# A change to a kernel

A Trainium2 kernel in raw Bass. Each change is traced through the code before it is run; then its result is given, and at the end why.

## The inputs

From the reference program:

~~~python
D_MODEL = 1024
BATCH = 1
SEQ = 2048
DEPTH = 1
DEC_BATCH = 1
DEC_SEQ = 32
PAST_LEN = 4096
CHUNK = 64
HEAD_DIM = 64
N_HEADS = 8
N_KV_HEADS = 2
GROUP = N_HEADS // N_KV_HEADS
ATTN_WIDTH = N_HEADS * HEAD_DIM
KV_WIDTH = N_KV_HEADS * HEAD_DIM
CONV_WIDTH = D_MODEL // 2
MIX_WIDTH = ATTN_WIDTH + CONV_WIDTH
IN_COLS = ATTN_WIDTH + 2 * KV_WIDTH + 2 * CONV_WIDTH
WINDOW = 128
WINDOW_CHUNKS = WINDOW // CHUNK
ROT_DIM = HEAD_DIM // 4
ROPE_THETA = 500000.0
ATTN_SCALE = HEAD_DIM ** -0.5
CONV_K = 31
FFN_CONV_K = 3
D_FF = 2816
PLE_DIM = 256
LN_EPS = 1e-5
DEEPNORM_ALPHA = (2.0 * DEPTH) ** 0.25
DEEPNORM_BETA = (8.0 * DEPTH) ** -0.25
kernel_name = 'hybrid_streaming_conformer_swa_step'
_drawn_inputs = setup_inputs
def setup_inputs(seed: int = 0) -> dict:
    key = jax.random.key(seed)
    ks = jax.random.split(key, 26)
    def nrm(k, shape, scale):
        return jax.random.normal(k, shape, jnp.float32) * scale
    return {
        'x_prompt': nrm(ks[0], (BATCH, SEQ, D_MODEL), 1.0),
        'x_sample': nrm(ks[1], (DEC_BATCH, DEC_SEQ, D_MODEL), 1.0),
        'p_prompt': nrm(ks[2], (DEPTH, BATCH, SEQ, PLE_DIM), 1.0),
        'p_sample': nrm(ks[3], (DEPTH, DEC_BATCH, DEC_SEQ, PLE_DIM), 1.0),
        'cache_attn_k': nrm(ks[4], (DEPTH, DEC_BATCH, WINDOW, N_KV_HEADS, HEAD_DIM), 1.0),
        'cache_attn_v': nrm(ks[5], (DEPTH, DEC_BATCH, WINDOW, N_KV_HEADS, HEAD_DIM), 1.0),
        'state_conv': nrm(ks[6], (DEPTH, DEC_BATCH, CONV_K - 1, CONV_WIDTH), 0.5),
        'state_ffn_conv': nrm(ks[7], (DEPTH, DEC_BATCH, FFN_CONV_K - 1, 2 * D_FF), 1.0),
        'w_in': nrm(ks[8], (DEPTH, D_MODEL, IN_COLS), D_MODEL ** -0.5),
        'attn_sinks': nrm(ks[9], (DEPTH, N_HEADS), 0.5),
        'conv_dw_w': nrm(ks[10], (DEPTH, CONV_K, CONV_WIDTH), CONV_K ** -0.5),
        'conv_dw_b': nrm(ks[11], (DEPTH, CONV_WIDTH), 0.02),
        'conv_ln_g': 1.0 + nrm(ks[12], (DEPTH, CONV_WIDTH), 0.02),
        'conv_ln_b': nrm(ks[13], (DEPTH, CONV_WIDTH), 0.02),
        'w_out': nrm(ks[14], (DEPTH, MIX_WIDTH, D_MODEL), MIX_WIDTH ** -0.5 * DEEPNORM_BETA),
        'ln1_g': 1.0 + nrm(ks[15], (DEPTH, D_MODEL), 0.02),
        'ln1_b': nrm(ks[16], (DEPTH, D_MODEL), 0.02),
        'w_up': nrm(ks[17], (DEPTH, D_MODEL, 2 * D_FF), D_MODEL ** -0.5),
        'ffn_dw_w': nrm(ks[18], (DEPTH, FFN_CONV_K, 2 * D_FF), FFN_CONV_K ** -0.5),
        'ffn_dw_b': nrm(ks[19], (DEPTH, 2 * D_FF), 0.02),
        'w_down': nrm(ks[20], (DEPTH, D_FF, D_MODEL), D_FF ** -0.5 * DEEPNORM_BETA),
        'ln2_g': 1.0 + nrm(ks[21], (DEPTH, D_MODEL), 0.02),
        'ln2_b': nrm(ks[22], (DEPTH, D_MODEL), 0.02),
        'w_pe': nrm(ks[23], (DEPTH, PLE_DIM, D_MODEL), PLE_DIM ** -0.5 * DEEPNORM_BETA),
        'w_pg': nrm(ks[24], (DEPTH, D_MODEL, D_MODEL), D_MODEL ** -0.5),
        'b_pg': nrm(ks[25], (DEPTH, D_MODEL), 0.02),
    }
def setup_inputs(seed=0):
    import zlib
    import numpy as np
    out = dict(_drawn_inputs(seed))
    spreads = {}
    factors = {'attn_sinks': 32.859,
     'conv_dw_b': 6.604,
     'conv_ln_g': 21.598,
     'conv_ln_b': 21.584,
     'ln1_g': 2.805,
     'ln1_b': 2.827,
     'ffn_dw_b': 7.32,
     'ln2_g': 7.561,
     'ln2_b': 7.76,
     'b_pg': 64.0}
    for name, (base, spread) in spreads.items():
        noise = np.random.default_rng([zlib.crc32(name.encode()), seed]).standard_normal(out[name].shape)
        drawn = base * np.exp(spread * noise) if base else spread * noise
        out[name] = jnp.asarray(drawn.astype(out[name].dtype))
    for name, factor in factors.items():
        out[name] = (out[name] * factor).astype(out[name].dtype)
    return out
~~~

## The kernel

This version passes the check below. Parts that the changes do not touch are left out, as marked.

~~~python
import numpy as np
import concourse.bass as bass
from concourse import mybir
F32 = mybir.dt.float32
F32R = mybir.dt.float32r
ALU = mybir.AluOpType
ACT = mybir.ActivationFunctionType
AX = mybir.AxisListType
P = 128
D_MODEL, SEQ, DEC, PAST = 1024, 2048, 32, 4096
CHUNK, HD, N_HEADS, N_KV, WINDOW = 64, 64, 8, 2, 128
ROT, THETA = HD // 4, 500000.0
ATTN_W, KV_W, CONV_W = N_HEADS * HD, N_KV * HD, D_MODEL // 2
CONV_K, FFN_K, D_FF, PLE = 31, 3, 2816, 256
EPS, ALPHA, SCALE = 1e-5, 2.0 ** 0.25, HD ** -0.5
TOKENS = SEQ + DEC
KB = D_MODEL // P
HB = ATTN_W // P
FB = D_FF // P
PB = PLE // P
HALO, FHALO = CONV_K - 1, FFN_K - 1
NEG = -1e30
LENS = [256, 384, 384, 384, 384, 256]
NT = len(LENS)
LAST = NT - 1
STARTS = [sum(LENS[:t]) for t in range(NT)]
GAP = LENS[LAST]
SMP = GAP + FHALO
WIDTH = LENS[:LAST] + [SMP + DEC]
WM = max(WIDTH)
COLS = SEQ + FHALO + DEC
# ... lines 32 to 34 left out
G_STATE = HALO + GAP
G_SMP = G_STATE + HALO
G_END = G_SMP + DEC
G_COLS = HALO + WM
UNITS = [n // P for n in LENS[:LAST]] + [LENS[LAST] // P + 1]
PARAMS, _at = {}, 0
for _n, _w in (("conv_w", HB * CONV_K), ("conv_b", HB), ("cln_g", HB), ("cln_b", HB), ("ln1_g", KB), ("ln1_b", KB),
# ... lines 42 to 45 left out
GLU = list(range(2 * HB))
KVQ = list(range(2 * HB, 2 * HB + 2 + HB))
IN_K, IN_V, IN_Q = 2 * HB, 2 * HB + 1, 2 * HB + 2
LATE = [IN_K] + list(range(IN_Q, IN_Q + HB))
N_IN = IN_Q + HB
PARTS = [list(range(0, 8)), list(range(8, 16)), list(range(16, FB))]
PANEL = {"in": 0, "out": N_IN, "pg": N_IN + KB, "u": N_IN + 2 * KB, "d": N_IN + 2 * KB + 2 * FB,
         "pe": N_IN + 2 * KB + 2 * FB + 3 * KB}
PANELS = PANEL["pe"] + KB
# ... lines 55 to 60 stand in the diff
        out.append(what)
    def mix_at(t, k):
        if k == 0:
            stage("vt", t)
        for u in range(UNITS[t]):
            for n, name in enumerate(("scores", "divide", "turn", "mixed")):
                if k == 1 + 4 * u + n:
                    stage(name, t, u)
        if k == 5 + 4 * (UNITS[t] - 1) + 1:
            stage("att_split", t)
# ... lines 71 to 75 left out
        if k in taps:
            stage("taps", t, *taps[k])
        if k in (7, 12, 20):
            stage("conv_in", t, {7: 1, 12: 2, 20: 3}[k])
        for name, n in (("tree", 25), ("mean", 26), ("centre", 26), ("square", 27), ("sqtree", 28), ("var", 29),
                        ("root", 29), ("scale", 30), ("affine", 31), ("lo", 32)):
# ... lines 82 to 92 stand in the diff
            left[0][1] -= m
            n -= m
            if not left[0][1]:
                left.pop(0)
    for g in GLU + KVQ:
        stage("in", 0, g)
        first_taps(head_taps.get(g, 0))
        if g == 7:
# ... lines 101 to 122 stand in the diff
        stage("tree", "ln1", i)
        fill = [("d", i - 1, 2, m) for m in range(KB)] if i else [("in", 1, g) for g in LATE]
        if 1 <= i < LAST:
            stage("x_load", i + 1)
            fill += [("in", i + 1, g) for g in GLU + KVQ]
        if 1 <= i < LAST:
            one = {2: ("mean", "centre"), 3: ("square",), 6: ("sqtree",), 9: ("var", "root"), 10: ("scale",),
                   12: ("affine",), 13: ("lo",)}
            two = {11: ("tree",), 13: ("mean", "centre"), 14: ("square",), 16: ("sqtree",), 18: ("var", "root"),
                   19: ("scale",), 21: ("affine",)}
        elif i:
            one = {0: ("mean", "centre", "square"), 3: ("var", "root", "scale", "affine", "lo")}
            two = {}
        else:
            one = {0: ("mean", "centre", "square"), 2: ("var", "root", "scale"), 4: ("affine",), 5: ("lo",)}
            two = {}
        if i == 0:
            one = {0: (0, "var", "root", "scale"), 1: (1, "affine"), 2: (2,), 3: ("lo", 3), 4: (4,)}
            for name in ("mean", "centre", "square"):
                stage(name, "ln1", 0)
        for n, g in enumerate(fill):
            stage(*g)
            for name in one.get(n, ()):
                if name in (0, 1, 2, 3, 4):
                    stage("rope", 1, LATE[name])
                    continue
                stage(name, "ln1", i)
            for name in two.get(n, ()):
# ... lines 151 to 163 left out
        for k, two_groups in enumerate(slots):
# ... lines 165 to 172 left out
            if k == 12:
                stage("res_low", i)
            if k == 5 and i + 2 < NT:
                stage("table", i + 2)
            if k == 24:
                stage("p_load", i)
            if k == 26:
                stage("p_split", i)
            if k == 33 and i < LAST:
                stage("xres", i + 1)
            if i < LAST:
                mix_at(i + 1, k)
            else:
                for name in late.get(k, ()):
                    stage(name, "ln2", i - 1)
    for m in range(KB):
        stage("d", LAST, 2, m)
    for name in ("tree", "mean", "centre", "square", "sqtree", "var", "root", "scale", "affine"):
        stage(name, "ln2", LAST)
# ... lines 192 to 194 left out
NUM = {e: n for n, e in enumerate(ORDER)}
DIRECT = (("cln", 0), ("ln1", 0), ("ln1", LAST), ("ln2", LAST))
LN_NO = {e[1:]: n for n, e in enumerate([e for e in PLAN if e[0] == "tree"])}
GROUPS = len(ORDER)
assert len(NUM) == GROUPS == NT * PANELS
# ... lines 200 to 205 stand in the diff
    return (t * (FB + PB) + j) % FS
def unit_no(t, u):
    return sum(UNITS[:t]) + u
class Chain:
    def __init__(self, eng, sem):
        self.eng, self.sem, self.n = eng, sem, 0
    def step(self, ins):
        ins.then_inc(self.sem, 1)
        self.n += 1
    def wait(self):
        self.eng.wait_ge(self.sem, self.n)
def build(nc, I, O):
    sem = nc.alloc_semaphore
    at = [-(-nc.sbuf_base // 32) * 32]
    def place(name, cols, dt=F32, offset=None):
        size = int(np.prod(cols)) * 4
        if offset is None:
            offset = at[0]
# ... lines 224 to 233 stand in the diff
        a_base = at[0]
        a_lo.append(place(f"a_lo{half}", [HB, WM], F32R))
        a_raw.append(place(f"a_raw{half}", [HB, WM], F32, offset=a_base))
    res = place("res", [KB, WM])
    w_raw = place("w_raw", [RS, 1024])
# ... lines 239 to 244 left out
    f_base = at[0]
    f_lo = place("f_lo", [FS, WM], F32R)
    x1_raw = place("x1_raw", [KB, WM], F32, offset=f_base)
    g_in = place("g_in", [HB, G_COLS])
    gate = place("gate", [2, WM])
    acc = place("acc", [2, WM])
    u_base = at[0]
    u_out = place("u_out", [2, 2, WM])
    turned = place("turned", [2, WM], offset=u_base)
# ... lines 254 to 256 left out
    sq_base = at[0]
    sq = place("sq", [KB, WM])
    prob = place("prob", [N_HEADS, P], offset=sq_base)
    prob_t = place("prob_t", [N_HEADS, P], offset=sq_base + N_HEADS * P * 4)
    v_tok = place("v_tok", [6, P], offset=sq_base + 2 * N_HEADS * P * 4)
# ... lines 262 to 265 left out
    ident = place("ident", [P])
    mean8 = place("mean8", [P])
    mean4 = place("mean4", [P])
    h_keep = place("h_keep", [KB, FHALO])
    zero = place("zero", [HB, FHALO])
# ... lines 271 to 280 left out
    assert at[0] <= nc.sbuf_usable_end, (at[0], nc.sbuf_usable_end)
    ps = nc.alloc_psum_tensor("ps", [P, 8, 512], F32)
    def prm(name, k=0):
        return par[:, PARAMS[name] + k:PARAMS[name] + k + 1]
    pe_main = sem("pe_main")
    raw_in = [sem(f"raw_in{k}") for k in range(RS)]
    w_hi_done, w_lo_done = sem("w_hi_done"), sem("w_lo_done")
    const_in, const_set, zero_set, state_in, cache_in = (
        sem(n) for n in ("const_in", "const_set", "zero_set", "state_in", "cache_in"))
    x_in = [sem("x_in0"), sem("x_in1")]
    x1_in, x_hi, x_lo = sem("x1_in"), sem("x_hi"), sem("x_lo")
    table_in = [sem("table_in0"), sem("table_in1")]
    xres_in = [sem(f"xres_in{k}") for k in range(XS)]
# ... lines 294 to 299 stand in the diff
        sem(n) for n in ("tap0_done", "taps_done", "silu_done", "prod_done", "f_hi_done", "f_lo_done", "kept_done"))
    sum_done, mean_done, centred, sq_done, sqsum_done, var_done, std_done, scaled, affine_done = (
        sem(n) for n in ("sum_done", "mean_done", "centred", "sq_done", "sqsum_done", "var_done", "std_done", "scaled",
                         "affine_done"))
    hi_done, h_halo, h_ready, mix_lo, att_hi, att_lo = (
        sem(n) for n in ("hi_done", "h_halo", "h_ready", "mix_lo", "att_hi", "att_lo"))
    vt_done, vtok_done, mask_set, s_done, neg_max, exp_done, prob_done, turn_done, probt_done, o_done, att_done = (
        sem(n) for n in ("vt_done", "vtok_done", "mask_set", "s_done", "neg_max", "exp_done", "prob_done", "turn_done",
                         "probt_done", "o_done", "att_done"))
    dve_step, act_step = sem("dve_step"), sem("act_step")
    y_out, rows_out, cache_out = sem("y_out"), sem("rows_out"), sem("cache_out")
    CONSTS = 3
    hi_no = {e: n for n, e in enumerate([e[1:] for e in PLAN if e[0] == "lo"])}
    def bank(e):
        return NUM[e] % MB
    def computed(eng, e):
        eng.wait_ge(pe_main, NUM[e] + 1)
    def taken(eng, e):
        kind, t, k = e[0:3]
        if kind == "in" and k < IN_K:
            eng.wait_ge(glu_done if k % 2 else gate_done, t * HB + k // 2 + 1)
        elif kind == "in" and k == IN_V:
            eng.wait_ge(v_done, t + 1)
        elif kind == "in":
            eng.wait_ge(qk_done, t * (1 + HB) + (k - IN_V if k >= IN_Q else 0) + 1)
# ... lines 325 to 337 left out
    def prompt_and_sample(t, prompt_at, sample_at):
        return [(0, prompt_at, LENS[t])] + ([(SMP, sample_at, DEC)] if t == LAST else [])
    def windows(t):
        return [(CHUNK * c, P) for c in range(LENS[t] // CHUNK)] + ([(K_CACHE, CHUNK + DEC)] if t == LAST else [])
    def unit(t, u):
        smp = t == LAST and u == UNITS[t] - 1
        return (DEC, CHUNK + DEC, True) if smp else (P, P, False)
    def ln_of(name, t):
        w = WIDTH[t]
        if name == "cln":
            return a_raw[1][:, :, 0:w], a_hi[:, HB:KB, 0:w], a_lo[1][:, :, 0:w], HB, w
        if name == "ln1":
            c = slice(FHALO, FHALO + w)
            return h_raw[:, :, c], h_hi[:, :, c], h_lo[:, :, c], KB, w
        return res[:, :, 0:w], None, None, KB, w
    with nc.Block() as block:
        @block.sync
        def _(sp):
            def first_loads():
                sp.dma_start(x1_raw[:, :, 0:WIDTH[1]], I["xT"].rearrange("(b p) t -> p b t", p=P)[:, :, STARTS[1]:STARTS[1] + WIDTH[1]]
                             ).then_inc(x1_in, 16)
                for t in range(2):
# ... lines 360 to 365 stand in the diff
                if n >= RS:
                    sp.wait_ge(w_lo_done, n - RS + 1)
                w = blocks_in(e) * P
                sp.dma_start(w_raw[:, n % RS, 0:w], I["panels"][panel_of(e), :, 0:w]).then_inc(raw_in[n % RS], 16)
                if n == RS:
                    first_loads()
            last = LAST % 2
            sp.wait_ge(qk_done, NT * (1 + HB))
            sp.wait_ge(v_done, NT)
            sp.dma_start(O["kp"], k_ext[:, last, K_CACHE - WINDOW:K_CACHE]).then_inc(rows_out, 16)
            sp.dma_start(O["vp"], v_ext[:, last, K_CACHE - WINDOW:K_CACHE]).then_inc(rows_out, 16)
            sp.dma_start(O["ks"][:, WINDOW - DEC:], k_ext[:, last, K_SMP:K_SMP + DEC]).then_inc(rows_out, 16)
            sp.dma_start(O["vs"][:, WINDOW - DEC:], v_ext[:, last, K_SMP:K_SMP + DEC]).then_inc(rows_out, 16)
            sp.wait_ge(glu_done, NT * HB)
            sp.wait_ge(state_in, 16)
            sp.dma_start(O["glast"][:, 0], g_in[:, :, G_STATE - HALO:G_STATE]).then_inc(rows_out, 16)
            sp.dma_start(O["glast"][:, 1], g_in[:, :, G_END - HALO:G_END]).then_inc(rows_out, 16)
            sp.wait_ge(kept_done, 2 * FB)
            sp.dma_start(O["ulast"], u_last[:]).then_inc(rows_out, 16)
            sp.wait_ge(rows_out, 7 * 16)
            sp.wait_ge(cache_out, 2 * 16)
            sp.wait_ge(y_out, 16 * (NT + 1))
        @block.gpsimd
        def _(pool):
            pool.memset(zero[:], 0.0)
            pool.memset(h_keep[:], 0.0).then_inc(zero_set, 1)
# ... lines 392 to 396 left out
            pool.memset(eps[:], EPS).then_inc(const_set, 1)
# ... lines 398 to 405 left out
        def _(pe):
            def ready(e):
# ... lines 408 to 413 left out
                elif kind == "u" and k == 0:
                    pe.wait_ge(h_ready, t + 1)
                    pe.wait_ge(h_halo, t + 1)
# ... lines 417 to 432 left out
            def group(e):
# ... lines 434 to 440 left out
                out = ps[:, n % MB, 0:w]
                for k, (hi, lo) in enumerate(xs):
# ... lines 443 to 445 left out
                    pe.matmul(out, w_hi[:, sl, c], lo, start=False, stop=False)
                    mm = pe.matmul(out, w_lo[:, sl, c], hi, start=False, stop=end)
                mm.then_inc(pe_main, 1)
            def values_by_token(t):
                pe.wait_ge(v_done, t + 1)
                if t == LAST:
                    pe.wait_ge(cache_in, 32)
                if t == 0:
                    pe.wait_ge(const_in, 16 * CONSTS)
                    pe.wait_ge(const_set, 1)
                else:
                    before = LN_NO["ln2", t - 2] if t >= 2 else LN_NO["ln1", 0]
                    pe.wait_ge(scaled, before + 1)
                for n, (c, keys) in enumerate(windows(t)):
                    mm = pe.transpose(ps[0:keys, AUX + n // 4, n % 4 * P:n % 4 * P + P], v_ext[:, t % 2, c:c + keys], ident[:])
                mm.then_inc(vt_done, 1)
            def scores(t, u):
                rows, keys, smp = unit(t, u)
                first = t == 0 and u == 0
                if u == 0:
                    pe.wait_ge(qk_done, (t + 1) * (1 + HB))
                    pe.wait_ge(vtok_done, t + 1)
                    if first:
                        pe.wait_ge(mask_set, 1)
                else:
                    pe.wait_ge(att_done, unit_no(t, u))
                for kv in range(N_KV):
                    r = slice(HD * kv, HD * kv + HD)
                    for h in range(HB):
                        if smp:
                            mm = pe.matmul(ps[0:DEC, AUX + kv, h * P:h * P + keys], q[r, t % 2, h, SMP:SMP + DEC],
                                           k_ext[r, t % 2, K_CACHE:K_CACHE + keys], start=True, stop=True)
                            continue
                        for ab in range(2):
                            none = CHUNK if first and ab == 0 else 0
                            c = u * P + ab * CHUNK
                            mm = pe.matmul(ps[CHUNK * ab:CHUNK * ab + CHUNK, AUX + kv, h * P + none:(h + 1) * P],
                                           q[r, t % 2, h, c:c + CHUNK], k_ext[r, t % 2, c + none:c + P],
                                           start=True, stop=True)
                mm.then_inc(s_done, 1)
            def turn(t, u):
                rows, keys, smp = unit(t, u)
                pe.wait_ge(prob_done, unit_no(t, u) + 1)
                for h in range(N_HEADS):
                    mm = pe.transpose(ps[0:keys, AUX + h // HB, h % HB * P:h % HB * P + rows], prob[0:rows, h, 0:keys],
                                      ident[0:rows, 0:rows])
                mm.then_inc(turn_done, 1)
            def mixed(t, u):
                rows, keys, smp = unit(t, u)
                n = DEC if smp else CHUNK
                pe.wait_ge(probt_done, unit_no(t, u) + 1)
                for kv in range(N_KV):
                    for ab in range(1 if smp else 2):
                        mm = pe.matmul(ps[HD * kv:HD * kv + HD, AUX, ab * HB * CHUNK:ab * HB * CHUNK + HB * n],
# ... lines 500 to 502 left out
                mm.then_inc(o_done, 1)
            def mean(name, t, done, arrived, b):
                ones = mean4 if name == "cln" else mean8
# ... lines 506 to 509 left out
                pe.matmul(ps[:, b, 0:WIDTH[t]], ones[:], sq[:, 0, 0:WIDTH[t]], start=True, stop=True).then_inc(done, 1)
            def sum_of_blocks(name, t, done, b, ones):
                z, hi, lo, nb, w = ln_of(name, t)
                n = LN_NO[name, t]
                if done is mean_done:
                    if n:
# ... lines 516 to 521 stand in the diff
                    else:
                        pe.wait_ge(down_done, (t + 1) * 3 * KB)
                else:
                    pe.wait_ge(sq_done, n + 1)
                    z = sq[:, :, 0:w]
                for k in range(nb):
                    if k == nb - 1 and name == "ln1" and done is mean_done:
# ... lines 529 to 537 stand in the diff
                    scores(*e[1:])
                elif e[0] == "turn":
                    turn(*e[1:])
                elif e[0] == "mixed":
                    mixed(*e[1:])
                elif e[0] == "mean":
                    mean(*e[1:], mean_done, sum_done, AUX)
                elif e[0] == "var":
                    mean(*e[1:], var_done, sqsum_done, AUX + 1)
        @block.scalar
        def _(act):
            steps = Chain(act, act_step)
            def cast(n):
# ... lines 551 to 554 left out
                act.copy(w_hi[:, n % WS, 0:w], w_raw[:, n % RS, 0:w]).then_inc(w_hi_done, 1)
            def load_x(t):
                src = I["xT"].rearrange("(b p) t -> p b t", p=P)[:, :, STARTS[t]:STARTS[t] + WIDTH[t]]
                if t:
                    computed(act, ("out", t - 1, KB - 1))
                for k in range(2):
                    act.dma_start(a_raw[k][:, :, 0:WIDTH[t]], src[:, HB * k:HB * k + HB]).then_inc(x_in[k], 16)
                if t == LAST:
                    act.wait_ge(halo_done, LAST * HB)
                    act.dma_start(g_in[:, :, G_STATE:G_SMP], I["g_state"]).then_inc(state_in, 16)
                    act.wait_ge(att_done, unit_no(LAST - 1, 0))
                    act.dma_start(k_ext[:, t % 2, K_CACHE:K_SMP], I["kc"][:, WINDOW - CHUNK:]).then_inc(cache_in, 16)
                    act.dma_start(v_ext[:, t % 2, K_CACHE:K_SMP], I["vc"][:, WINDOW - CHUNK:]).then_inc(cache_in, 16)
            def split_x(t):
                w = WIDTH[t]
                if t == 1:
                    act.wait_ge(x1_in, 16)
                    act.copy(f_hi[:, 0:KB, 0:w], x1_raw[:, :, 0:w]).then_inc(x_hi, 1)
                else:
                    for k in range(2):
                        act.wait_ge(x_in[k], 16 * max(1, t))
                        act.copy(a_hi[:, HB * k:HB * k + HB, 0:w], a_raw[k][:, :, 0:w]).then_inc(x_hi, 1)
            def load_table(t):
                w = WIDTH[t]
                act.wait_ge(qk_done, (t - 1) * (1 + HB))
                act.dma_start(cos[:, t % 2, 0:w], I["cos"][:, STARTS[t]:STARTS[t] + w]).then_inc(table_in[t % 2], 16)
                act.dma_start(sin[:, t % 2, 0:w], I["sin"][:, STARTS[t]:STARTS[t] + w]).then_inc(table_in[t % 2], 16)
            def load_xres(t, m):
# ... lines 583 to 587 left out
                act.dma_start(xres[:, n % XS, 0:WIDTH[t]], I["xT"][m * P:m * P + P, STARTS[t]:STARTS[t] + WIDTH[t]]
                              ).then_inc(xres_in[n % XS], 16)
            def take_in(e):
                _, t, k = e
                w = WIDTH[t]
                if k < IN_K and k % 2 == 0:
                    n = t * HB + k // 2
                    computed(act, e)
                    if n >= 2:
                        act.wait_ge(glu_done, n - 1)
                    act.activation(gate[:, n % 2, 0:w], ps[:, bank(e), 0:w], ACT.Sigmoid).then_inc(gate_done, 1)
                elif k == IN_V:
                    if t:
                        before = LENS[t - 1]
                        act.wait_ge(qk_done, (t - 1) * (1 + HB) + 1)
                        act.wait_ge(v_done, t)
                        act.copy(k_ext[:, t % 2, 0:CHUNK], k_ext[:, 1 - t % 2, before:before + CHUNK])
                        act.copy(v_ext[:, t % 2, 0:CHUNK], v_ext[:, 1 - t % 2, before:before + CHUNK])
                    computed(act, e)
                    for tok, c, cnt in prompt_and_sample(t, CHUNK, K_SMP):
                        ins = act.copy(v_ext[:, t % 2, c:c + cnt], ps[:, bank(e), tok:tok + cnt])
# ... lines 609 to 616 stand in the diff
                    act.wait_ge(conv_read, n)
                if t == LAST:
                    act.wait_ge(state_in, 16)
                act.copy(ps[:, CONV_BANK, 0:cols], g_in[:, c, 0:cols]).then_inc(conv_in, 1)
# ... lines 621 to 626 stand in the diff
                half, j = b % 2, b // 2
                blk = PARAMS["ffn_w"] + 4 * b
                src, n = ps[:, bank(e), :], t * FB + j
                computed(act, e)
                if t == LAST:
                    act.copy(u_last[:, 0, b, :], src[:, GAP:GAP + FHALO])
                    act.copy(u_last[:, 1, b, :], src[:, w:w + FHALO]).then_inc(kept_done, 1)
                    steps.step(act.copy(src[:, FHALO + GAP:FHALO + SMP], u_state[:, b, :]))
# ... lines 635 to 639 left out
                if j == 0 and 0 < t < LAST:
                    act.wait_ge(qk_done, (t + 2) * (1 + HB))
                act.activation(u_out[:, n % 2, half, 0:w], src[:, 0:w], ACT.Identity, bias=par[:, blk + 3:blk + 4],
                               scale=par[:, blk:blk + 1]).then_inc(tap0_done, 1)
            def silu(t, j):
                n = t * FB + j
                act.wait_ge(taps_done, 2 * n + 2)
                act.activation(ps[:, bank(("u", t, 2 * j + 1)), 0:WIDTH[t]], u_out[:, n % 2, 0, 0:WIDTH[t]], ACT.Silu
                               ).then_inc(silu_done, 1)
            def f_high(t, j):
# ... lines 650 to 652 left out
                act.copy(f_hi[:, f_slot(t, j), 0:WIDTH[t]], ps[:, bank(("u", t, 2 * j + 1)), 0:WIDTH[t]]).then_inc(f_hi_done, 1)
# ... lines 654 to 661 left out
            def load_p(t):
                for k in range(PB):
                    act.wait_ge(z_done, (t + 1) * KB)
                    act.dma_start(xres[:, k, 0:WIDTH[t]],
                                  I["pT"][k * P:k * P + P, STARTS[t]:STARTS[t] + WIDTH[t]]).then_inc(p_in, 16)
# ... lines 667 to 696 left out
            def take_turned(t, u):
# ... lines 698 to 702 left out
                ins.then_inc(probt_done, 1)
            def take_mixed(t, u):
# ... lines 705 to 716 left out
                act.copy(dst, src).then_inc(att_done, 1)
            def split_attention(t):
                act.wait_ge(att_done, unit_no(t, UNITS[t]))
                act.copy(a_hi[:, 0:HB, 0:WIDTH[t]], a_raw[0][:, :, 0:WIDTH[t]]).then_inc(att_hi, 1)
            def squares(name, t):
                z, hi, lo, nb, w = ln_of(name, t)
# ... lines 723 to 727 left out
            def root(name, t):
                n, w = LN_NO[name, t], WIDTH[t]
# ... lines 730 to 732 left out
                act.activation(ps[:, AUX + 1, 0:w], ps[:, AUX + 1, 0:w], ACT.Sqrt, bias=eps[:, 0:1]).then_inc(std_done, 1)
            def affine(name, t):
                z, hi, lo, nb, w = ln_of(name, t)
                func = ACT.Silu if name == "cln" else ACT.Identity
# ... lines 737 to 739 left out
                for k in range(nb):
                    r = z[:, k, :]
                    ins = act.activation(r, r, func, bias=prm(name + "_b", k), scale=prm(name + "_g", k))
                ins.then_inc(affine_done, 1)
                act.wait_ge(affine_done, LN_NO[name, t] + 1)
                if name != "ln2":
                    act.copy(hi, z).then_inc(hi_done, 1)
# ... lines 747 to 751 left out
            for name, dst in (("par", par[:]), ("ident", ident[:]), ("u_state", u_state[:])):
                act.dma_start(dst, I[name]).then_inc(const_in, 16)
            act.dma_start(O["ks"][:, 0:WINDOW - DEC], I["kc"][:, DEC:]).then_inc(cache_out, 16)
            act.dma_start(O["vs"][:, 0:WINDOW - DEC], I["vc"][:, DEC:]).then_inc(cache_out, 16)
            cast(0)
# ... lines 757 to 765 stand in the diff
                if what in MAIN:
                    if what == "in":
                        take_in(e)
                    elif what == "u":
                        first_tap(e)
                    elif what == "pg":
                        ple_gate(e)
                    if NUM[e] + WS < GROUPS:
                        cast(NUM[e] + WS)
                    if what == "out" and e[2] + XS < KB:
                        load_xres(e[1], e[2] + XS)
                elif what == "x_load":
                    load_x(e[1])
                elif what == "x_split":
                    split_x(e[1])
                elif what == "table":
                    load_table(e[1])
                elif what == "xres":
                    for m in range(XS):
# ... lines 785 to 790 stand in the diff
                    f_high(*e[1:])
                elif what == "p_load":
                    load_p(e[1])
                elif what == "p_split":
                    split_p(e[1])
                elif what == "vt":
                    tokens_of_values(e[1])
                elif what == "scores":
                    exps(*e[1:])
                elif what == "turn":
                    take_turned(*e[1:])
                elif what == "mixed":
# ... lines 803 to 805 left out
                elif what == "square":
                    squares(*e[1:])
                elif what == "root":
                    root(*e[1:])
                elif what == "affine":
                    affine(*e[1:])
        @block.vector
        def _(dve):
            own = Chain(dve, dve_step)
            def split_x(t):
                w = WIDTH[t]
# ... lines 817 to 825 left out
            def take_in(e, now=False):
                _, t, k = e
                w, src = WIDTH[t], ps[:, bank(e), :]
                if k < IN_K and k % 2:
# ... lines 830 to 832 left out
                    if t:
                        dve.wait_ge(halo_done, (t - 1) * HB + c + 1)
# ... lines 835 to 837 left out
                    ins.then_inc(glu_done, 1)
# ... lines 839 to 856 left out
            def take_out(e):
# ... lines 858 to 860 left out
                if m == 0 and t:
                    before = WIDTH[t - 1]
                    own.step(dve.tensor_copy(h_lo[:, :, 0:FHALO], h_lo[:, :, before:before + FHALO]))
                    own.wait()
                    dve.tensor_copy(h_hi[:, :, 0:FHALO], h_hi[:, :, before:before + FHALO]).then_inc(h_halo, 1)
                    dve.wait_ge(h_halo, t + 1)
# ... lines 867 to 895 left out
            def take_down(e):
                _, t, part, m = e
                w, n = WIDTH[t], (t * 3 + part) * KB + m
                computed(dve, e)
                r = res[:, m, 0:w]
                if part == 0:
                    if m == 0 and t:
                        dve.wait_ge(y_out, 16 * t)
                    dve.scalar_tensor_tensor(r, h_hi[:, m, FHALO:FHALO + w].bitcast(F32), ALPHA, ps[:, bank(e), 0:w],
                                             ALU.mult, ALU.add).then_inc(down_done, 1)
                else:
                    if m == 0:
                        own.wait()
                    dve.tensor_tensor(r, r, ps[:, bank(e), 0:w], ALU.add).then_inc(down_done, 1)
            def add_low(t):
                w = WIDTH[t]
                dve.wait_ge(down_done, (t * 3 + 1) * KB)
                own.step(dve.scalar_tensor_tensor(res[:, :, 0:w], h_lo[:, :, FHALO:FHALO + w].bitcast(F32), ALPHA,
                                                  res[:, :, 0:w], ALU.mult, ALU.add))
            def take_ple(e):
                _, t, m = e
                w, n = WIDTH[t], t * KB + m
                g, r, both = gate[:, n % 2, 0:w], res[:, m, 0:w], ps[:, bank(e), 0:w]
                computed(dve, e)
                dve.wait_ge(sig_done, n + 1)
                dve.wait_ge(down_done, (t * 3 + 1) * KB + KB)
                dve.tensor_tensor(both, both, g, ALU.mult).then_inc(ple_done, 1)
                dve.wait_ge(ple_done, n + 1)
# ... lines 924 to 930 stand in the diff
                    dve.wait_ge(conv_in, n + 1)
                for k in range(first, first + count):
                    if k == CONV_K:
                        convolved(t, c)
                        marks.clear()
                        return
                    dst, src = both[k % 2][:, 0:w], ps[:, CONV_BANK, k:k + w]
                    cw = prm("conv_w", c * CONV_K + k)
# ... lines 939 to 943 left out
                    else:
                        ins = dve.tensor_scalar(dst, src, cw, prm("conv_b", c), ALU.mult, ALU.add)
                    if k == CONV_K - 1:
                        ins.then_inc(conv_read, 1)
                    else:
                        own.step(ins)
                    marks.append(own.n)
                if t == 0 and len(marks) == CONV_K:
                    marks.clear()
# ... lines 953 to 966 stand in the diff
            def maxima(t, u):
                rows, keys, smp = unit(t, u)
                n = unit_no(t, u)
                dve.wait_ge(s_done, n + 1)
                if n:
                    dve.wait_ge(neg_max, n)
                src = ps[0:rows, AUX:AUX + 2, :].rearrange("p b (h k) -> p (b h) k", h=HB)[:, :, 0:keys]
# ... lines 974 to 980 left out
            def divide(t, u):
# ... lines 982 to 990 left out
            def split_attention(t):
                dve.wait_ge(att_hi, t + 1)
                w = WIDTH[t]
                dve.tensor_tensor(a_lo[0][:, :, 0:w], a_raw[0][:, :, 0:w], a_hi[:, 0:HB, 0:w].bitcast(F32), ALU.subtract
                                  ).then_inc(att_lo, 1)
            def tree(src, nb, w, done):
# ... lines 997 to 1004 left out
            def sums(name, t):
                if (name, t) in DIRECT:
                    return
                z, hi, lo, nb, w = ln_of(name, t)
# ... lines 1009 to 1019 left out
            def centre(name, t):
                z, hi, lo, nb, w = ln_of(name, t)
# ... lines 1022 to 1024 left out
            def square_sums(name, t):
                z, hi, lo, nb, w = ln_of(name, t)
# ... lines 1027 to 1030 left out
            def scale(name, t):
                z, hi, lo, nb, w = ln_of(name, t)
# ... lines 1033 to 1038 left out
            def rest(name, t):
                z, hi, lo, nb, w = ln_of(name, t)
                dve.wait_ge(hi_done, hi_no[name, t] + 1)
                dve.tensor_tensor(lo, z, hi.bitcast(F32), ALU.subtract).then_inc(mix_lo if name == "cln" else h_ready, 1)
            split_x(0)
            dve.wait_ge(const_in, 16 * CONSTS)
            for e in PLAN:
# ... lines 1046 to 1059 left out
                    add_low(e[1])
                elif what == "x_low":
                    split_x(e[1])
                elif what == "taps":
                    taps(*e[1:])
                elif what == "conv_add":
                    convolved(*e[1:])
                elif what == "vt" and e[1] == 0:
                    dve.wait_ge(vtok_done, 1)
                    for b in range(2):
                        ins = dve.memset(ps[0:CHUNK, AUX + b, :].rearrange("p (h k) -> p h k", h=HB)[:, :, 0:CHUNK], NEG)
                    ins.then_inc(mask_set, 1)
                elif what == "product":
                    product(*e[1:])
                elif what == "f_split":
                    f_low(*e[1:])
                elif what == "p_split":
                    split_p(e[1])
                elif what == "scores":
                    maxima(*e[1:])
                elif what == "divide":
                    divide(*e[1:])
                elif what == "att_split":
                    split_attention(e[1])
                elif what == "tree":
                    sums(*e[1:])
                elif what == "centre":
                    centre(*e[1:])
                elif what == "sqtree":
                    square_sums(*e[1:])
                elif what == "scale":
                    scale(*e[1:])
                elif what == "lo":
# ... lines 1093 to 1116 left out
def tables():
    half = ROT // 2
    freq = (np.float32(THETA) ** (-np.arange(half, dtype=np.float32) * np.float32(2.0 / ROT))).astype(np.float32)
    pos = np.concatenate([np.arange(SEQ), PAST + np.arange(DEC)]).astype(np.float32)
    ang = (pos[None, :] * freq[:, None]).astype(np.float32).astype(np.float64)
    cos, sin = np.ones((P, TOKENS), np.float32), np.zeros((P, TOKENS), np.float32)
    for h in range(0, P, HD):
        cos[h:h + half] = cos[h + half:h + ROT] = np.cos(ang)
        sin[h:h + half] = -np.sin(ang)
        sin[h + half:h + ROT] = np.sin(ang)
    return cos, sin
def with_gap(v):
    return np.concatenate([v[:, :SEQ], np.zeros((v.shape[0], FHALO), np.float32), v[:, SEQ:]], 1)
def blocks_of(v):
    return v.reshape(-1, P).T
def kernel(**inputs):
    import concourse.bacc as _bacc
    from concourse.bass_utils import run_bass_kernel_spmd as _run
    a = {k: np.asarray(v) for k, v in inputs.items()}
    w = {k: a[k][0] for k in a if k.startswith(("w_", "conv_", "ln", "ffn_", "b_", "attn_"))}
    cos, sin = tables()
    ffn = np.concatenate([w["ffn_dw_w"], w["ffn_dw_b"][None]], 0).reshape(4, 2 * FB, P)[:, UP_ORDER]
    par = np.concatenate([
        w["conv_dw_w"].reshape(CONV_K, HB, P).transpose(2, 1, 0).reshape(P, -1), blocks_of(w["conv_dw_b"]),
        blocks_of(w["conv_ln_g"]), blocks_of(w["conv_ln_b"]), blocks_of(w["ln1_g"]), blocks_of(w["ln1_b"]),
        blocks_of(w["ln2_g"]), blocks_of(w["ln2_b"]), blocks_of(w["b_pg"]),
        np.broadcast_to(w["attn_sinks"], (P, N_HEADS)), ffn.transpose(2, 1, 0).reshape(P, -1)], 1)
    arrays = {
# ... lines 1145 to 1150 stand in the diff
        "u_state": a["state_ffn_conv"][0, 0].reshape(FHALO, 2 * FB, P)[:, UP_ORDER].transpose(2, 1, 0),
    }
    arrays = {k: np.ascontiguousarray(v) for k, v in arrays.items()}
    shapes = {"yT": (D_MODEL, TOKENS), "kp": (P, WINDOW), "vp": (P, WINDOW), "ks": (P, WINDOW), "vs": (P, WINDOW),
              "glast": (P, 2, HB, HALO), "ulast": (P, 2, 2 * FB, FHALO)}
    nc = _bacc.Bacc("TRN2", target_bir_lowering=False, num_devices=1)
    ins = {k: nc.dram_tensor(f"in_{k}", v.shape, mybir.dt.from_np(v.dtype), kind="ExternalInput").ap() for k, v in arrays.items()}
# ... lines 1158 to 1160 left out
    o = {k: np.asarray(r[f"out_{k}"]) for k in shapes}
    y = o["yT"].T
    back = np.argsort(UP_ORDER)
    rows = lambda t: t.T.reshape(1, 1, WINDOW, N_KV, HD)
    conv = lambda n: o["glast"][:, n].transpose(2, 1, 0).reshape(1, 1, HALO, CONV_W)
    ffn_rows = lambda n: o["ulast"][:, n][:, back].transpose(2, 1, 0).reshape(1, 1, FHALO, 2 * D_FF)
    return (y[None, 0:SEQ], y[None, SEQ:], rows(o["kp"]), rows(o["vp"]), conv(0), ffn_rows(0),
            rows(o["ks"]), rows(o["vs"]), conv(1), ffn_rows(1))
~~~

## The check

Each version is built for the chip and then run in the instruction-level simulator with its race detector on. The run must end, and the outputs must be finite and agree with the reference within bounds. A version can fail by a data race, a semaphore race, a deadlock, NaN or inf, wrong values, a read of memory that it has not written, or a refusal by the build. The simulator fills memory that was never written with NaN and refuses most reads of bytes that still belong to an earlier tile.

## Change 1, to the kernel above

~~~diff
--- before.py
+++ after.py
@@ -55,6 +55,7 @@
 MAIN = ("in", "out", "u", "d", "pg", "pe")
 MB, WS, RS, FS, XS = 5, 5, 3, 9, 3
 CONV_BANK, AUX = 5, 6
+CONV_AT = HALO + LENS[0]
 def plan():
     out = []
     def stage(*what):
@@ -82,11 +83,11 @@
             if k == n:
                 stage(name, "cln", t)
     head_taps = {1: 7, 2: 7, 3: 6, 4: 7, 5: 6, 6: 6, 7: 4, 8: 1, 10: 2, 11: 2, 12: 2, 13: 2}
-    left = [[0, 31], [1, 31], [2, 31], [3, 31]]
+    left = [[c, CONV_K] for c in range(HB - 1)]
     def first_taps(n):
         while n and left:
             c, k = left[0]
-            if k == 31:
+            if k == CONV_K:
                 stage("conv_in", 0, c)
             m = min(n, k)
             stage("taps", 0, c, m)
@@ -101,22 +102,27 @@
             stage("x_split", 1)
         if g == IN_V:
             stage("x_low", 1)
-    ahead = {0: [("vt", 0)], 1: [("scores", 0, 0)], 4: [("turn", 0, 0)], 5: [("mixed", 0, 0)], 6: [("scores", 0, 1)]}
-    after = {2: [("divide", 0, 0)], 3: [("conv_add", 0, 0), ("conv_add", 0, 1)], 7: [("divide", 0, 1), ("conv_add", 0, 2)],
-             8: [("turn", 0, 1)]}
-    for n, g in enumerate(GLU + [IN_V]):
-        for what in ahead.get(n, ()):
+    before = {0: [("vt", 0)], 1: [("conv_pe", 0), ("scores", 0, 0)], 3: [("turn", 0, 0)],
+              4: [("mixed", 0, 0), ("conv_pe", 1), ("scores", 0, 1)]}
+    behind = {1: [("conv_out", 0)], 2: [("divide", 0, 0)], 3: [("conv_add", 0, 0)], 4: [("conv_out", 1), ("conv_add", 0, 1)],
+              5: [("divide", 0, 1), ("turn", 0, 1)]}
+    for n, g in enumerate(GLU[:6]):
+        for what in before.get(n, ()):
             stage(*what)
         stage("in", 1, g)
-        for what in after.get(n, ()):
+        for what in behind.get(n, ()):
             stage(*what)
-        first_taps((9, 4, 8, 8, 10, 6, 10, 6, 4)[n])
+        first_taps((9, 6, 8, 8, 8, 1000)[n])
+    stage("conv_add", 0, 2)
     stage("mixed", 0, 1)
     stage("att_split", 0)
-    first_taps(1000)
-    stage("conv_add", 0, 3)
-    for name in ("tree", "mean", "centre", "square", "sqtree", "var", "root", "scale", "affine", "lo"):
+    for name in ("tree", "mean", "centre", "square"):
         stage(name, "cln", 0)
+    stage("in", 1, GLU[6])
+    for name in ("sqtree", "var", "root", "scale", "affine", "lo"):
+        stage(name, "cln", 0)
+    stage("in", 1, GLU[7])
+    stage("in", 1, IN_V)
     for i in range(NT):
         for m in range(KB):
             stage("out", i, m)
@@ -200,6 +206,8 @@
 SUM_NO = {e: n for n, e in enumerate([e for e in LN_NO if e not in DIRECT])}
 def panel_of(e):
     return PANEL[e[0]] + (e[2] * KB + e[3] if e[0] == "d" else e[2])
+def conv_no(t, c):
+    return t * HB + c - (t > 0)
 def blocks_in(e):
     return len(PARTS[e[2]]) if e[0] == "d" else PB if e[0] == "pe" else KB
 def f_slot(t, j):
@@ -224,10 +232,12 @@
             at[0] += -(-size // 32) * 32
         return nc.alloc_sbuf_tensor_at(name, [P, *cols], dt, offset=offset)
     HW = FHALO + WM
+    diag = nc.alloc_sbuf_tensor_at("diag", [P, CONV_K, P], F32, offset=at[0])
     h_hi = place("h_hi", [KB, HW], F32R)
     h_base = at[0]
     h_lo = place("h_lo", [KB, HW], F32R)
     h_raw = place("h_raw", [KB, HW], F32, offset=h_base)
+    assert CONV_K * P <= 2 * KB * HW
     a_hi = place("a_hi", [KB, WM], F32R)
     a_lo, a_raw = [], []
     for half in range(2):
@@ -294,6 +304,7 @@
     p_in, p_hi, p_lo = sem("p_in"), sem("p_hi"), sem("p_lo")
     gate_done, glu_done, qk_done, v_done = (sem(n) for n in ("gate_done", "glu_done", "qk_done", "v_done"))
     conv_in, conv_read, conv_done, halo_done = sem("conv_in"), sem("conv_read"), sem("conv_done"), sem("halo_done")
+    diag_in, conv_pe, conv_out = sem("diag_in"), sem("conv_pe"), sem("conv_out")
     z_done, down_done, sig_done, ple_done, ple_added = (
         sem(n) for n in ("z_done", "down_done", "sig_done", "ple_done", "ple_added"))
     tap0_done, taps_done, silu_done, prod_done, f_hi_done, f_lo_done, kept_done = (
@@ -360,6 +371,7 @@
                     c = slice(STARTS[t], STARTS[t] + WIDTH[t])
                     sp.dma_start(cos[:, t, 0:WIDTH[t]], I["cos"][:, c]).then_inc(table_in[t], 16)
                     sp.dma_start(sin[:, t, 0:WIDTH[t]], I["sin"][:, c]).then_inc(table_in[t], 16)
+                sp.dma_start(diag[:], I["diag"]).then_inc(diag_in, 16)
                 for m in range(XS):
                     sp.dma_start(xres[:, m, 0:WIDTH[0]], I["xT"][m * P:m * P + P, 0:WIDTH[0]]).then_inc(xres_in[m], 16)
             for n, e in enumerate(ORDER):
@@ -516,6 +528,7 @@
                         pe.wait_ge(scaled, n)
                     if name == "cln":
                         pe.wait_ge(conv_done, 1)
+                        pe.wait_ge(conv_out, 2)
                         pe.wait_ge(att_done, unit_no(t, UNITS[t]))
                     elif name == "ln1":
                         pe.wait_ge(z_done, (t + 1) * KB - 1)
@@ -529,9 +542,23 @@
                         pe.wait_ge(z_done, (t + 1) * KB)
                     mm = pe.matmul(ps[:, b, 0:w], ones[:], z[:, k, :], start=k == 0, stop=k == nb - 1)
                 mm.then_inc(done, 1)
+            def convolve(piece):
+                if piece:
+                    pe.wait_ge(conv_out, 1)
+                else:
+                    pe.wait_ge(diag_in, 16)
+                    pe.wait_ge(glu_done, HB)
+                    pe.wait_ge(const_set, 1)
+                for k in range(CONV_K):
+                    c = piece * P + k
+                    mm = pe.matmul(ps[:, CONV_BANK, CONV_AT:CONV_AT + P], diag[:, k, :], g_in[:, HB - 1, c:c + P],
+                                   start=k == 0, stop=k == CONV_K - 1)
+                mm.then_inc(conv_pe, 1)
             for e in PLAN:
                 if e[0] in MAIN:
                     group(e)
+                elif e[0] == "conv_pe":
+                    convolve(e[1])
                 elif e[0] == "vt":
                     values_by_token(e[1])
                 elif e[0] == "scores":
@@ -609,8 +636,8 @@
                     ins.then_inc(v_done, 1)
             def conv_input(t, c):
                 cols = G_END if t == LAST else HALO + WIDTH[t]
-                n = t * HB + c
-                act.wait_ge(glu_done, n + 1)
+                n = conv_no(t, c)
+                act.wait_ge(glu_done, t * HB + c + 1)
                 if n == 0:
                     act.wait_ge(const_set, 1)
                 else:
@@ -621,6 +648,18 @@
                 if t < LAST:
                     act.wait_ge(conv_in, n + 1)
                     act.copy(g_in[:, c, 0:HALO], g_in[:, c, LENS[t]:LENS[t] + HALO]).then_inc(halo_done, 1)
+            def take_convolved(piece):
+                act.wait_ge(conv_pe, piece + 1)
+                if piece == 0:
+                    act.wait_ge(const_in, 16 * CONSTS)
+                    computed(act, ("in", 0, N_IN - 1))
+                act.activation(a_raw[1][:, HB - 1, piece * P:piece * P + P], ps[:, CONV_BANK, CONV_AT:CONV_AT + P], ACT.Identity,
+                               bias=prm("conv_b", HB - 1)).then_inc(conv_out, 1)
+                if piece:
+                    act.copy(g_in[:, HB - 1, 0:HALO], g_in[:, HB - 1, LENS[0]:LENS[0] + HALO]).then_inc(halo_done, 1)
+                    act.wait_ge(zero_set, 1)
+                    act.copy(h_lo[:, :, 0:FHALO], h_keep[:])
+                    act.copy(h_hi[:, :, 0:FHALO], h_keep[:]).then_inc(h_halo, 1)
             def first_tap(e):
                 _, t, b = e
                 w = WIDTH[t]
@@ -757,9 +796,6 @@
             split_x(0)
             for n in range(1, WS):
                 cast(n)
-            act.wait_ge(zero_set, 1)
-            act.copy(h_lo[:, :, 0:FHALO], h_keep[:])
-            act.copy(h_hi[:, :, 0:FHALO], h_keep[:]).then_inc(h_halo, 1)
             act.wait_ge(const_in, 16 * CONSTS)
             for e in PLAN:
                 what = e[0]
@@ -785,6 +821,8 @@
                         load_xres(e[1], m)
                 elif what == "conv_in":
                     conv_input(*e[1:])
+                elif what == "conv_out":
+                    take_convolved(e[1])
                 elif what == "product":
                     silu(*e[1:])
                 elif what == "f_split":
@@ -924,7 +962,7 @@
                 dve.tensor_tensor(r, r, both, ALU.add).then_inc(ple_added, 1)
             marks = []
             def taps(t, c, count):
-                n, w = t * HB + c, G_SMP - HALO + DEC if t == LAST else WIDTH[t]
+                n, w = conv_no(t, c), G_SMP - HALO + DEC if t == LAST else WIDTH[t]
                 both = (res[:, 2 * c, :], res[:, 2 * c + 1, :]) if t == 0 else (acc[:, 0, :], acc[:, 1, :])
                 first = len(marks)
                 if first == 0:
@@ -953,14 +991,14 @@
             def convolved(t, c):
                 even, odd = (res[:, 2 * c, :], res[:, 2 * c + 1, :]) if t == 0 else (acc[:, 0, :], acc[:, 1, :])
                 own.wait()
-                dve.wait_ge(conv_read, t * HB + c + 1)
+                dve.wait_ge(conv_read, conv_no(t, c) + 1)
                 if c == 0:
                     computed(dve, ("in", t, N_IN - 1))
                     if t == LAST:
                         own.step(dve.memset(a_raw[1][:, :, GAP:SMP], 0.0))
                 for tok, col, cnt in prompt_and_sample(t, 0, G_SMP - HALO):
                     ins = dve.tensor_tensor(a_raw[1][:, c, tok:tok + cnt], odd[:, col:col + cnt], even[:, col:col + cnt], ALU.add)
-                    if t == 0 and c == HB - 1:
+                    if t == 0 and c == HB - 2:
                         ins.then_inc(conv_done, 1)
                     else:
                         own.step(ins)
@@ -1145,6 +1183,7 @@
         "xT": with_gap(np.concatenate([a["x_prompt"][0], a["x_sample"][0]], 0).T),
         "pT": with_gap(np.concatenate([a["p_prompt"][0, 0], a["p_sample"][0, 0]], 0).T),
         "panels": panels_of(w["w_in"], w["w_out"], w["w_pg"], w["w_pe"], w["w_up"], w["w_down"]),
+        "diag": np.eye(P, dtype=np.float32)[:, None] * w["conv_dw_w"][:, CONV_W - P:].T[:, :, None],
         "par": par, "ident": np.eye(P, dtype=np.float32), "cos": with_gap(cos), "sin": with_gap(sin),
         "kc": a["cache_attn_k"][0, 0].reshape(WINDOW, P).T, "vc": a["cache_attn_v"][0, 0].reshape(WINDOW, P).T,
         "g_state": a["state_conv"][0, 0].reshape(HALO, HB, P).transpose(2, 1, 0),
~~~

### Trace

1. Hunks in order.
- `CONV_AT = HALO + LENS[0]` = 30 + 256 = 286, a column of PSUM bank 5.
- `left` drops block 3 (`HB` = 4): VectorE runs 93 taps for tile 0.
- Plan: new stages `conv_pe`, `conv_out`; new tap counts; `in` 1,6 moves among the `cln` stages, `in` 1,7 / `IN_V` behind them.
- `conv_no(t, c)`: numbering without block (0,3).
- `diag` [128, 31, 128] fp32 laid over `h_hi`/`h_lo`.
- Semaphores `diag_in`, `conv_pe`, `conv_out`.
- SP loads `diag`.
- `sum_of_blocks` for `cln` waits `conv_out` 2.
- `convolve`: 31 matmuls into `ps[:, 5, 286:414]`; plan dispatch.
- `conv_input` uses `conv_no`.
- `take_convolved`: reads bank 5, writes `a_raw[1]` block 3, `g_in` halo, `h_lo`/`h_hi` halos.
- The early halo zeroing and its `zero_set` wait are removed; dispatch of `conv_out`.
- `taps`, `convolved` use `conv_no`; `conv_done` moves to c = 2.
- Host array `diag`.

2. Tap counts. `head_taps` sums to 7+7+6+7+6+6+4+1+2+2+2+2 = 52: block 0 whole and taps 0..20 of block 1. The remaining 41 go as follows. n=0: taps 21..29 of block 1. n=1: tap 30 of block 1, `conv_in` (0,2), taps 0..4 of block 2. n=2: 5..12. n=3: 13..20. n=4: 21..28. n=5: 29, 30. `conv_add` (0,1) at n=4 and (0,2) after the loop follow their taps.

3. Counters. `conv_no` gives 0, 1, 2 for tile 0, then (1,0) = 3, (1,3) = 6, (5,3) = 22. `conv_in` and `conv_read` each rise once per VectorE block, so `act.wait_ge(conv_read, n)` for (1,0) asks 3, which tap 30 of block 2 supplies. `glu_done` keeps `t * HB + c + 1`. `halo_done` reaches 3 from `conv_input` (the third at n=1) and 4 from `take_convolved(1)` at n=4. `take_in` for (1,7) waits 4, and (1,5) waits 3. Every count is reachable.

4. Values of `convolve`. `diag[p, k, q]` = eye[p, q] · w[k, 384 + p], shape (128, 31, 128). The product is w[k, 384+q] · `g_in[q, 3, c:c+128]`. Piece 0 reads columns 0..157 over all k, and piece 1 reads 128..285, inside the 286 valid ones. Both operands are fp32 in SBUF, the output is 128 fp32 columns in one bank, and `start` stands on k = 0. No other accumulation group in the printed code uses bank 5, so clearing its written-bits hurts nothing. The bias `conv_b` column 3 is added on evacuation. The arithmetic matches the taps.

5. Aliasing of `diag`. It takes 3968 floats: all 8 · 386 = 3088 of `h_hi` and 880 of `h_lo`. Does anything write those bytes before the reads end? The halo copies now follow `act.wait_ge(conv_pe, piece + 1)` with piece 1, attached to the last matmul, and matmuls complete in program order. The writes of `h_raw` in `take_out` stand in lines left out. The DMA is met by `pe.wait_ge(diag_in, 16)`. `h_halo` still becomes 1 before `u` (0,0) waits for it, and the `zero_set` wait moved with the copies. No SBUF is added.

6. `g_in` block 3. Reads wait `glu_done` 4 and `const_set` 1; the zeroing of the halo columns is in lines left out. The halo copy to columns 0:30 follows `conv_pe` 2. Tile 1's write of block 3 follows `halo_done` 4. Closed by those two waits.

7. `a_raw[1]` block 3. The write follows `computed(act, ("in", 0, N_IN - 1))`, so tile 0's matmuls are done with `a_lo[1]`. The reader waits `conv_out` 2 and `conv_done` 1. Piece 1's matmuls overwrite columns 286:414 only after `pe.wait_ge(conv_out, 1)`. At byte level this region is ordered.

8. Bank 5 as a bank. VectorE reads `ps[:, CONV_BANK, k:k + w]` with w = 256: tap 21 reads 21:277, tap 29 reads 29:285, tap 30 reads 30:286. TensorE writes 286:414. The bytes are disjoint, but both cover all 128 partitions of bank 5. The Trainium skill, "PSUM — Partial Sum Buffer", states that two engines on one bank and quadrant at once collide even at different columns, that reads against reads count too, and that guarding must go by bank and not by address.

9. Is piece 0 ordered against the taps of n=0? TensorE's stream is `vt` 0, `in` (1,0), `convolve(0)`. Its waits are `diag_in` 16, `glu_done` 4 and `const_set` 1. `glu_done` reached 4 at g = 7 of tile 0, before tap 21. The other waits of `in` (1,0) are in lines left out; in plan order only work staged up to `in` (1,0) can feed them, and taps 21..29 are staged after it. On VectorE, these taps have `first` = 21, so they skip `dve.wait_ge(conv_in, n + 1)`, which was met long before. Before them VectorE waits `vtok_done` 1, which follows only the `vt` transposes that precede `convolve(0)`. No printed line makes VectorE wait `conv_pe` or TensorE wait `conv_read`. The 31 matmul writes and nine tap reads of bank 5 have no order in either direction, and both are released at about the same point.

10. Piece 1 repeats it. It stands at n=4 after `mixed` (0,0), which follows `probt_done`, `turn_done` and `prob_done` from `divide` at n=2. That divide is staged before taps 5..12 of block 2. Taps 5..20 are bound only to earlier VectorE work and to work staged up to `in` (1,3), which precedes piece 1 on TensorE. They can overlap the matmuls in bank 5.

11. ScalarE's read in `take_convolved(0)` of 286:414 waits `conv_pe` 1 only. Tap 30 of block 1 on VectorE reads 30:286 of the same bank and waits for nothing from `conv_out`. That is a third unordered pair, read against read. `take_convolved(1)` meets taps 21..28 of block 2 in the same way.

12. Deadlock. `convolve(1)` needs `conv_out` 1 from n=1. `take_convolved(1)` needs `conv_pe` 2, issued just before `in` (1,4). `in` (1,6) sits behind `square`; its gate, n = 7, waits `glu_done` 6 from `in` (1,3). The `cln` mean needs `conv_done`, `conv_out` 2 and `att_done` 2, all staged earlier. No cycle appears.

13. Weighing. Counters, values, aliasing and byte-level order hold. What does not hold is the bank: TensorE, ScalarE and VectorE share bank 5 with no semaphore between them, and the missing order is there on every schedule. The first pair met is `convolve(0)` writing against taps 21..29 of block 1 reading. A pass would need the detector to judge by bytes alone, since columns 286:414 and 0:286 never overlap; the check counts a bank conflict as a data race. The forecast is a data race on PSUM bank 5.

Verdict before the run: it fails with a data race (chance of passing: 24 in 100).

### Result

The version failed with a data race.

~~~text
PsumBankConflict: PSUM bank conflict (core 0): PE WRITE(ps) and the earlier DVE READ(ps) both use PSUM bank 5, partitions 0-31, and nothing orders them: the earlier instruction is DVE instruction #67 and engine PE is only synchronized with DVE instructions through #55.
Prior Instruction I-24385 : DVE TensorScalarPtr wait:S[dve_step]>=51 out=[dt.float32@res_58_set+768:[[3072, 128], [1, 256]]] in=[dt.float32@ps_set+2576:[[4096, 128], [1, 256]], dt.float32@par_80_set+47:[[360, 128], [1, 1]], dt.float32@res_58_set+768:[[3072, 128], [1, 256]]] op0=AluOpType.mult reverse0=False op1=AluOpType.add reverse1=False apply_transpose=False is_tensor_scalar_addr=False is_scalar_tensor_tensor=True is_tensor_tensor_scan=False negate_second_output=False  update:S[dve_step]++1
Current Instruction I-3724 :  PE Matmult wait:S[const_set]>=1 out=[dt.float32@ps_set+2846:[[4096, 128], [1, 128]]] in=[dt.float32@g_in_68_set+1242:[[1656, 128], [1, 128]], dt.float32@diag_49_set:[[3968, 128], [1, 128]]] start_tensor_calc=True stop_tensor_calc=False tile_size=(128, 128) tile_position=(0, 0) 
~~~

## Trying a fix

Step 9 found it: PE writes ps+2846, bank 5 column 286, in `convolve(0)`; DVE #67 reads ps+2576, tap 16 of block 1, earlier even than tap 21. PE knows DVE through #55. Steps 10 and 11 go too: both pieces move to bank `AUX + 1` behind `mixed`.

~~~diff
--- before.py
+++ after.py
@@ -103,7 +103,7 @@
         if g == IN_V:
             stage("x_low", 1)
-    before = {0: [("vt", 0)], 1: [("conv_pe", 0), ("scores", 0, 0)], 3: [("turn", 0, 0)],
-              4: [("mixed", 0, 0), ("conv_pe", 1), ("scores", 0, 1)]}
-    behind = {1: [("conv_out", 0)], 2: [("divide", 0, 0)], 3: [("conv_add", 0, 0)], 4: [("conv_out", 1), ("conv_add", 0, 1)],
+    before = {0: [("vt", 0)], 1: [("scores", 0, 0)], 3: [("turn", 0, 0)],
+              4: [("mixed", 0, 0), ("conv_pe", 0), ("conv_out", 0), ("scores", 0, 1)]}
+    behind = {2: [("divide", 0, 0)], 3: [("conv_add", 0, 0)], 4: [("conv_add", 0, 1)],
               5: [("divide", 0, 1), ("turn", 0, 1)]}
     for n, g in enumerate(GLU[:6]):
@@ -116,4 +116,6 @@
     stage("conv_add", 0, 2)
     stage("mixed", 0, 1)
+    stage("conv_pe", 1)
+    stage("conv_out", 1)
     stage("att_split", 0)
     for name in ("tree", "mean", "centre", "square"):
@@ -482,4 +484,6 @@
                 else:
                     pe.wait_ge(att_done, unit_no(t, u))
+                    if t == 0:
+                        pe.wait_ge(conv_out, 1)
                 for kv in range(N_KV):
                     r = slice(HD * kv, HD * kv + HD)
@@ -552,5 +556,5 @@
                 for k in range(CONV_K):
                     c = piece * P + k
-                    mm = pe.matmul(ps[:, CONV_BANK, CONV_AT:CONV_AT + P], diag[:, k, :], g_in[:, HB - 1, c:c + P],
+                    mm = pe.matmul(ps[:, AUX + 1, CONV_AT:CONV_AT + P], diag[:, k, :], g_in[:, HB - 1, c:c + P],
                                    start=k == 0, stop=k == CONV_K - 1)
                 mm.then_inc(conv_pe, 1)
@@ -654,5 +658,5 @@
                     act.wait_ge(const_in, 16 * CONSTS)
                     computed(act, ("in", 0, N_IN - 1))
-                act.activation(a_raw[1][:, HB - 1, piece * P:piece * P + P], ps[:, CONV_BANK, CONV_AT:CONV_AT + P], ACT.Identity,
+                act.activation(a_raw[1][:, HB - 1, piece * P:piece * P + P], ps[:, AUX + 1, CONV_AT:CONV_AT + P], ACT.Identity,
                                bias=prm("conv_b", HB - 1)).then_inc(conv_out, 1)
                 if piece:
~~~

Behind `mixed`, `probt_done` has released bank 7, and `mixed` writes bank 6 only. `scores(0, 1)` waits `conv_out` 1, and the `cln` mean waits `conv_out` 2, before bank 7 is reused. `conv_out` 0 precedes that scores stage on ScalarE, so no cycle arises; `halo_done` 4 still precedes `in` (1,7). The risk is left-out code in `take_turned`, or a second fault, such as one around `h_halo`, that the first conflict hid. Chance of passing: 77 in 100.

The patched version passed the check.

The pass confirms that `convolve` and `take_convolved` are clear of the taps' bank and that their new place in bank 7 is ordered. The patch cures the fault; it was not run on a chip. That `probt_done` frees bank 7 rests on left-out lines of `take_turned`. Given up: both pieces are staged later, and `scores` (0,1) also waits for ScalarE's evacuation. The added `conv_out` wait was not tested alone.

## Why change 1 failed

The rule comes from the Trainium skill, "PSUM — Partial Sum Buffer": two engines on one bank and quadrant need an order, whatever their columns. Before the change, the printed users of bank 5 were ScalarE's copy and the taps, ordered by `conv_in` and `conv_read`.

On a chip (not run), matmuls overlapping any unordered tap raise `PSUM_COLLISION`, status 1004, with wrong reads.

The trace in hindsight. Steps 8 and 9 decided it: disjoint columns in bank 5, no order between `convolve(0)` and the taps. Step 13 is false in "The first pair met is `convolve(0)` writing against taps 21..29 of block 1": the reported read is an earlier tap of block 1, staged after `in` (0,11) in the tile 0 loop. Step 13 is also false in "with no semaphore between them": `conv_pe` orders ScalarE's evacuation after the matmuls, and `conv_in` and `conv_read` order ScalarE's copy and the taps; the order that is missing is between the taps and the new accesses. Step 11 is false in "waits `conv_pe` 1 only": `take_convolved(0)` also waits `const_in` and the last `in` group of tile 0, but neither orders it against tap 30 of block 1. Step 9 examined only taps 21..29 and missed the earlier unordered ones; it rested on left-out waits of `in` (1,0), and steps 5 and 6 on left-out writes. The result settles step 13's doubt: for two engines in PSUM the detector judges by bank and quadrant, not bytes. The pairs of steps 10 and 11 were not reached, and the patched version lacks them.

To carry over. When a change puts a new access into free columns of a PSUM bank that another engine reads or writes, check that waits order it, directly or through other engines, against each access of another engine to that bank and quadrant, including those staged earlier that the new access's waits do not yet cover.
